# A change to a kernel

A Trainium2 kernel in raw Bass. Each change is traced through the code before it is run; then its result is given, and at the end why.

## The inputs

From the reference program:

~~~python
D_MODEL = 1024
BATCH = 1
SEQ = 512
DEPTH = 1
DEC_BATCH = 8
DEC_SEQ = 4
PAST_LEN = 2048
PAGE_SIZE = 128
HEAD_DIM = 64
H_SB = 8
H_DIL = 8
D_SB = H_SB * HEAD_DIM
D_DIL = H_DIL * HEAD_DIM
DIL_CONFIGS = ((128, 1), (512, 4), (2048, 16))
DIL_SPAN = 128
WIN_MAX = 2048
Q_BLOCK = 128
ROPE_THETA = 10000.0
SB_BIAS_INIT = -6.0
PEER_HEADS = 8
PEER_NKEYS = 128
PEER_N = PEER_NKEYS * PEER_NKEYS
PEER_DKEY = 256
PEER_TOPK = 16
PEER_TOKEN_BLOCK = 256
DN_ALPHA = (2.0 * DEPTH) ** 0.25
DN_BETA = (8.0 * DEPTH) ** -0.25
LN_EPS = 1e-5
kernel_name = 'hybrid_stickbreak_dilated_peer_step'
_drawn_inputs = setup_inputs
def setup_inputs(seed: int = 0) -> dict:
    key = jax.random.key(seed)
    ks = jax.random.split(key, 20)
    n_pages = PAST_LEN // PAGE_SIZE
    n_used = DEC_BATCH * n_pages
    n_pool = n_used + n_used // 4
    page_table = jax.random.permutation(ks[0], n_pool)[:n_used].reshape(DEC_BATCH, n_pages).astype(jnp.int32)
    n_buf = min(WIN_MAX, PAST_LEN)
    d_in = 3 * D_SB + 3 * D_DIL
    col_scale = jnp.concatenate([jnp.ones((2 * D_SB,)), jnp.full((D_SB,), DN_BETA),
                                 jnp.ones((2 * D_DIL,)), jnp.full((D_DIL,), DN_BETA)])
    w_in = jax.random.normal(ks[1], (D_MODEL, d_in), jnp.float32) * (D_MODEL ** -0.5) * col_scale[None, :]
    w_out = jax.random.normal(ks[2], (D_SB + D_DIL, D_MODEL), jnp.float32) * ((D_SB + D_DIL) ** -0.5) * DN_BETA
    return {
        'x_prompt': jax.random.normal(ks[3], (BATCH, SEQ, D_MODEL), jnp.float32),
        'x_sample': jax.random.normal(ks[4], (DEC_BATCH, DEC_SEQ, D_MODEL), jnp.float32),
        'cache_k_sb': jax.random.normal(ks[5], (n_pool, PAGE_SIZE, H_SB, HEAD_DIM), jnp.float32),
        'cache_v_sb': jax.random.normal(ks[6], (n_pool, PAGE_SIZE, H_SB, HEAD_DIM), jnp.float32) * DN_BETA,
        'page_table': page_table,
        'state_k_win': jax.random.normal(ks[7], (DEC_BATCH, n_buf, H_DIL, HEAD_DIM), jnp.float32),
        'state_v_win': jax.random.normal(ks[8], (DEC_BATCH, n_buf, H_DIL, HEAD_DIM), jnp.float32) * DN_BETA,
        'w_in': w_in,
        'w_out': w_out,
        'sb_logit_bias': SB_BIAS_INIT + 0.1 * jax.random.normal(ks[17], (H_SB,), jnp.float32),
        'ln1_g': 1.0 + 0.02 * jax.random.normal(ks[9], (D_MODEL,), jnp.float32),
        'ln1_b': 0.02 * jax.random.normal(ks[10], (D_MODEL,), jnp.float32),
        'peer_wq': jax.random.normal(ks[11], (D_MODEL, PEER_HEADS * PEER_DKEY), jnp.float32) * (D_MODEL ** -0.5),
        'peer_subkeys': jax.random.normal(ks[12], (2, PEER_NKEYS, PEER_DKEY // 2), jnp.float32) * ((PEER_DKEY // 2) ** -0.5),
        'peer_u': jax.random.normal(ks[13], (PEER_N, D_MODEL), jnp.float32) * (D_MODEL ** -0.5),
        'peer_v': jax.random.normal(ks[14], (PEER_N, D_MODEL), jnp.float32) * DN_BETA,
        'ln2_g': 1.0 + 0.02 * jax.random.normal(ks[15], (D_MODEL,), jnp.float32),
        'ln2_b': 0.02 * jax.random.normal(ks[16], (D_MODEL,), jnp.float32),
    }
def setup_inputs(seed=0):
    import zlib
    import numpy as np
    out = dict(_drawn_inputs(seed))
    spreads = {}
    factors = {'sb_logit_bias': 8.0, 'ln2_g': 2.86, 'ln2_b': 2.857}
    for name, (base, spread) in spreads.items():
        noise = np.random.default_rng([zlib.crc32(name.encode()), seed]).standard_normal(out[name].shape)
        drawn = base * np.exp(spread * noise) if base else spread * noise
        out[name] = jnp.asarray(drawn.astype(out[name].dtype))
    for name, factor in factors.items():
        out[name] = (out[name] * factor).astype(out[name].dtype)
    return out
~~~

## The kernel

This version passes the check below. Parts that the changes do not touch are left out, as marked.

~~~python
from contextlib import ExitStack
import numpy as np
import concourse.bass as bass
from concourse import mybir
F32 = mybir.dt.float32
F32R = mybir.dt.float32r
BF16 = mybir.dt.bfloat16
I32 = mybir.dt.int32
U32 = mybir.dt.uint32
ALU = mybir.AluOpType
ACT = mybir.ActivationFunctionType
AX_X = mybir.AxisListType.X
# ... lines 13 to 16 left out
DB, DT = 8, 4
NS = DB * DT
# ... lines 19 to 30 left out
TK = 16
# ... lines 32 to 57 left out
ATTENTION = 2 * NT * DH + 2 * (H + NPAIR) * NS + NPAIR * DB * 2 * DT
# ... lines 59 to 64 left out
def constants():
    r = np.arange(P)
    ident = np.eye(P, dtype=np.float32)
    tri = (r[:, None] >= r[None, :]).astype(np.float32)
    ones = np.ones((P, P), np.float32)
    diag = np.where(r[None, :] > r[:, None], 0.0, NEG)
    iota = np.broadcast_to(r, (P, P))
    square = np.concatenate([ident, tri, ones, diag, iota], axis=1).astype(np.float32)
    def log_count(dist):
        count = ((dist >= 0) & (dist <= SPAN)).astype(np.int64)
        for dil in DILS[1:]:
            count = count + ((dist >= 0) & (dist % dil == 0) & (dist <= SPAN * dil))
        return np.where(count > 0, np.log(np.maximum(count, 1)) / SCALE, NEG)
    q = np.arange(SEQ)
    prompt = log_count(q[:, None] - q[None, :]).reshape(NT - 1, P, SEQ).transpose(1, 0, 2)
    near = WIN - NEAR * P + np.arange(NEAR * P)
    g = np.arange(FAR * P)
    far = 16 * (g // 4) + g % 4
    t = np.arange(DT)
    rows = WIN + np.tile(t, P // DT)
    window = log_count(rows[:, None] - np.concatenate([near, far])[None, :])
    s = np.arange(NS)
    fresh = log_count(rows[:, None, None] - (WIN + s % DT)[None, None, :])
    own = (s // DT)[None, None, :] == np.arange(DB)[None, :, None]
    fresh = np.where(own, np.broadcast_to(fresh, (P, DB, NS)), NEG)
    new = np.where((s[:, None] // DT == np.arange(DB)[None, :])[:, :, None]
                   & ((s % DT)[:, None, None] < np.tile(t, H)[None, None, :]), 0.0, NEG)
    pos = np.zeros((NT, P), np.float32)
    pos[:4] = np.arange(SEQ).reshape(4, P)
    pos[4, :NS] = PAST + s % DT
    inv = np.float32(10000.0) ** (-np.arange(HD // 2, dtype=np.float32) / np.float32(HD // 2))
    ang = (pos[:, :, None] * inv[None, None, :]).astype(np.float32).transpose(1, 0, 2)
    f = lambda a: np.ascontiguousarray(a.astype(np.float32))
    return {
        "square": f(square),
        "count_prompt": f(prompt.reshape(P, -1)),
        "count_window": f(window),
        "count_fresh": f(fresh.reshape(P, -1)),
        "mask_new": f(new.reshape(NS, -1)),
        "cosine": f(np.cos(ang).reshape(P, -1)),
        "sine": f(np.sin(ang).reshape(P, -1)),
    }
class Steps:
    def __init__(self, eng, sem):
        self.eng, self.sem, self.base, self.n = eng, sem, 0, 0
    def do(self, ins):
        ins.then_inc(self.sem, 1)
        self.n += 1
    def wait(self, back=0):
        self.eng.wait_ge(self.sem, self.base + (self.n - back))
    def link(self, ins):
        self.do(ins)
        self.wait()
    def enter(self, i, per_turn):
        self.start, self.per_turn = self.n, per_turn
        self.base = i * per_turn
    def leave(self, turns):
        assert self.n - self.start == self.per_turn, (self.n - self.start, self.per_turn)
        self.base, self.n = 0, self.start + turns * self.per_turn
def build(nc, x_prompt, x_sample, cache_k_sb, cache_v_sb, page_table, state_k_win, state_v_win,
          w_in, w_out, sb_logit_bias, ln1_g, ln1_b, peer_wq, peer_subkeys, peer_u, peer_v, ln2_g, ln2_b,
          square, count_prompt, count_window, count_fresh, mask_new, cosine, sine,
          y_prompt, y_sample, k_sb_prompt, v_sb_prompt, k_sb_sample, v_sb_sample,
          k_win_prompt, v_win_prompt, k_win_sample, v_win_sample):
    with ExitStack() as ctx:
        kept = ctx.enter_context(nc.sbuf_tensor("kept", [P, KEPT], F32))
        pages_sb = ctx.enter_context(nc.sbuf_tensor("pages_sb", [1, DB * PAGES], I32))
        psum = ctx.enter_context(nc.psum_tensor("psum", [P, 8 * BANK], F32))
        gates_dram = nc.dram_tensor("gates_dram", [NCHUNK, P, NK * CHUNK], F32).ap()
        gelu_dram = nc.dram_tensor("gelu_dram", [SETS, P, ND], F32).ap()
        made = {}
        AGAIN = {"early_in_0": "dl_out_scaled", "early_in_1": "dl_scores", "early_turned": "dl_turn",
                 "early_copied": "dl_turned", "early_hidden": "o_t_copied", "early_gelu": "o_t_ready",
                 "early_out_0": "x_prompt_in", "early_out_1": "counts_in",
                 "dw_rows": "dl_neg", "dw_rows_turned": "dl_inverse", "vw_in": "dl_out",
                 "sample_scores": "tail_cleared", "sample_rows_in": "square_in",
                 "pick_made": "proj_copied", "best_less": "sb_scores", "gate_exp": "sb_weights",
                 "ijg_ready": "qk_copied_dve", "ijg_turn": "q_copied_act", "ijg_turned": "staged_cleared",
                 "dotted": "x_high", "added": "x_low", "rows_gelu": "proj_ready", "rows_gated": "qk_ready",
                 "u_rows_in_0": "sample_apart", "u_rows_in_1": "sb_logits", "u_rows_in_2": "x_t_ready",
# ... lines 145 to 151 stand in the diff
                made[name] = ctx.enter_context(nc.semaphore(name))
            return made[name]
        place, era, era_tensor = [0], ExitStack(), [None]
        def take_in(stack, name, cols):
            era_tensor[0] = stack.enter_context(nc.sbuf_tensor(name, [P, cols], F32)), cols, place[0]
        def open_era(name, cols):
            era.close()
            place[0] = KEPT
            take_in(era, name, cols)
        def take(cols, at=None):
            if at is not None:
                place[0] = at
            o = place[0]
            place[0] = o + cols
            if place[0] <= KEPT:
                return kept[:, o:o + cols]
            tensor, size, base = era_tensor[0]
            assert o >= base and place[0] <= base + size, (o, place[0], base, size)
            return tensor[:, o - base:o - base + cols]
        def bank(b, n=1):
            return psum[:, b * BANK:(b + n) * BANK]
        x_nat = take(NT * D).rearrange("p (t d) -> p t d", t=NT)
        sq = take(5 * P)
        ident, tri, ones, diag, iota = (sq[:, i * P:(i + 1) * P] for i in range(5))
        small = take(384)
        o_t = take(KD * NP).rearrange("p (c n) -> p c n", c=KD)
        ERA = place[0]
        assert ERA == KEPT
        open_era("attention", ATTENTION)
        v_n = {k: take(NT * DH).rearrange("p (t d) -> p t d", t=NT) for k in ("sb", "dil")}
        q_s = {k: take(H * NS).rearrange("p (h s) -> p h s", h=H) for k in ("sb", "dil")}
        k_s = {k: take(NPAIR * NS).rearrange("p (c s) -> p c s", c=NPAIR) for k in ("sb", "dil")}
        q_wide = take(NPAIR * DB * 2 * DT).rearrange("p (c b n) -> p c b n", c=NPAIR, b=DB)
        SAMPLE = place[0]
        assert SAMPLE == KEPT + ATTENTION
        work_era = ExitStack()
        take_in(work_era, "prompt", ALL_COLUMNS - SAMPLE - PROJ_R)
        q_z = {k: take(H * N).rearrange("p (h n) -> p h n", h=H) for k in ("sb", "dil")}
        k_t = {k: take(NPAIR * N).rearrange("p (c n) -> p c n", c=NPAIR) for k in ("sb", "dil")}
        WORK = place[0]
        over = sem("stage_over")
        WITHOUT_POOL = (1, 4)
        stage = {}
        def end_stage(eng):
            name = eng.engine
            stage[name] = stage.get(name, 0) + 1
            if eng is nc.gpsimd and stage[name] in WITHOUT_POOL:
                return
            eng.drain().then_inc(over, 1)
            eng.wait_ge(over, 5 * stage[name] - len([n for n in WITHOUT_POOL if n <= stage[name]]))
        def clear_semaphores(sp):
            for name in AGAIN.values():
                sp.sem_clear(sem(name))
            sp.drain().then_inc(sem("cleared"), 1)
        def await_cleared(eng):
            eng.wait_ge(sem("cleared"), 1)
        programs = {"sp": [], "pe": [], "act": [], "dve": [], "pool": []}
        def part(engine):
            return programs[engine].append
        steps = {}
        def own_steps(eng, name):
            if name not in steps:
                steps[name] = Steps(eng, sem(f"{name}_step"))
            return steps[name]
        WC = DH // 2
        w_sb = [take(KD // 2 * WC, WORK + e * KD // 2 * WC).rearrange("p (k c) -> p k c", c=WC) for e in range(2)]
        proj_tensor = work_era.enter_context(nc.sbuf_tensor("projection_parts", [P, PROJ_R], F32R))
        x_r = proj_tensor[:, 0:2 * KD * N].rearrange("p (s k n) -> p s k n", s=2, k=KD)
        w_in_r = [proj_tensor[:, 2 * KD * (N + e * WC):2 * KD * (N + (e + 1) * WC)].rearrange("p (s k c) -> p s k c", s=2, k=KD)
               for e in range(2)]
        rope_a = take(NT * H * 32, WORK + KD * WC)
        rope_b = take(NT * H * 32, ERA - KD * NP)
        cos_sb, sin_sb = take(NT * 32), take(NT * 32)
        staged = [v_n["dil"], take(NT * DH).rearrange("p (t c) -> p t c", t=NT)]
        assert place[0] <= ERA
        GROUPS = ("q_sb", "k_sb", "q_dil", "k_dil", "v_sb", "v_dil")
        COLUMN = {"q_sb": 0, "k_sb": 1, "v_sb": 2, "q_dil": 3, "k_dil": 4, "v_dil": 5}
        x_rows = x_prompt.rearrange("b (t p) d -> p (b t) d", p=P)
        xs_rows = x_sample.rearrange("b t d -> (b t) d")
        w_in_g = w_in.rearrange("(e k p) (g c) -> g e p k c", e=2, p=P, c=WC)
        NG_IN = 2 * len(GROUPS)
        X_IN = ("x_prompt_in", "x_in_1", "x_in_2", "x_in_3", "small_in")
        def rows_of(t):
            return P if t < NT - 1 else NS
        def proj_out(c, half, t):
            kind = GROUPS[c].split("_")[1]
            to = v_n[kind] if GROUPS[c][0] == "v" else staged[c % 2]
            return to[0:rows_of(t), t, half * WC:(half + 1) * WC]
# ... lines 240 to 256 left out
        def _(pool):
            def rows_out(tile, prompt, sample, name, ready, value):
# ... lines 259 to 262 left out
                else:
                    for b in range(DB):
# ... lines 265 to 277 left out
            pool.wait_ge(sem("k_dil_out"), (1 + DB) * 16)
# ... lines 279 to 375 left out
        def _(dve):
# ... lines 377 to 380 left out
            for kind in ("sb", "dil"):
                halves = q_z[kind].rearrange("p (c e) n -> p c e n", e=2)
                dve.memset(halves[64:128, :, 0, :], 0.0).then_inc(sem("staged_cleared"), 1)
                dve.memset(halves[0:64, :, 1, :], 0.0).then_inc(sem("staged_cleared"), 1)
            def qk_copy(c):
                kind = GROUPS[c].split("_")[1]
                for t in range(NT):
                    v = 5 * c + t
                    dve.wait_ge(sem("qk_ready"), v + 1)
                    r = rows_of(t)
                    src = bank(4 + v % 4).rearrange("p (c n) -> p c n", c=NPAIR)[:, :, 0:r]
                    if GROUPS[c][0] == "k":
                        dve.tensor_copy(k_t[kind][:, :, t * P:t * P + r], src).then_inc(sem("qk_copied_dve"), 1)
                    else:
                        to = q_z[kind].rearrange("p (c e) n -> p c e n", e=2)
                        dve.tensor_copy(to[64:128, :, 1, t * P:t * P + r], src[64:128]).then_inc(sem("qk_copied_dve"), 1)
            st = own_steps(dve, "dve")
            def rope(c):
                dve.wait_ge(sem("proj_copied"), 10 * c + 10)
                x = staged[c % 2].rearrange("p t (h e d) -> p t h e d", e=2, d=32)
                x1, x2 = x[:, :, :, 0, :], x[:, :, :, 1, :]
                ta, tb = (a.rearrange("p (t h d) -> p t h d", t=NT, h=H) for a in (rope_a, rope_b))
                cos, sin = (a.rearrange("p (t o d) -> p t o d", t=NT, o=1).to_broadcast([P, NT, H, 32])
                            for a in (cos_sb, sin_sb))
                st.do(dve.tensor_tensor(ta, x1, cos, ALU.mult))
                st.link(dve.tensor_tensor(tb, x2, sin, ALU.mult))
                st.do(dve.tensor_tensor(rope_a, rope_a, rope_b, ALU.subtract))
                st.link(dve.tensor_tensor(x1, x1, sin, ALU.mult))
                st.link(dve.tensor_tensor(tb, x2, cos, ALU.mult))
                st.link(dve.tensor_tensor(x2, x1, tb, ALU.add))
                dve.tensor_copy(x1, ta).then_inc(sem("roped"), 1)
            def w_low(g):
                if g < NG_IN:
                    for e in range(2):
                        dve.wait_ge(sem("w_high"), 2 * g + e + 1)
                        ks = slice(4 * e, 4 * e + 4)
                        dve.tensor_tensor(w_in_r[g % 2][:, 1, ks, :], w_sb[e], w_in_r[g % 2][:, 0, ks, :], ALU.subtract)\
                            .then_inc(sem("w_low"), 1)
            for u in range(2 * NT):
                dve.wait_ge(sem("x_high"), u + 1)
                ks, cols = slice(4 * (u % 2), 4 * (u % 2) + 4), slice(u // 2 * P, u // 2 * P + rows_of(u // 2))
                dve.tensor_tensor(x_r[:, 1, ks, cols], bank(u % 4).rearrange("p (k n) -> p k n", k=4)[:, :, 0:rows_of(u // 2)],
                                  x_r[:, 0, ks, cols], ALU.subtract).then_inc(sem("x_low"), 1)
            w_low(0)
            w_low(1)
            dve.wait_ge(sem("angles_in"), 2 * 16)
            for c in range(5):
                w_low(2 * c + 2)
                w_low(2 * c + 3)
                if c >= 1:
                    qk_copy(c - 1)
                if c in (2, 3):
                    rope(c)
            dve.wait_ge(sem("q_copied_act"), 10)
            dve.wait_ge(sem("qk_copied_dve"), 20)
            dve.wait_ge(sem("roped"), 2)
            for kind in ("sb", "dil"):
                dve.tensor_copy(q_s[kind], q_z[kind][:, :, SEQ:N]).then_inc(sem("sample_apart"), 1)
                dve.tensor_copy(k_s[kind], k_t[kind][:, :, SEQ:N]).then_inc(sem("sample_apart"), 1)
            dve.wait_ge(sem("sample_apart"), 4)
            for pair in range(NPAIR):
                for e in range(2):
                    h = 2 * pair + e
                    dve.tensor_copy(q_wide[:, pair, :, e * DT:(e + 1) * DT],
                                    q_s["dil"][:, h, :].rearrange("p (b t) -> p b t", t=DT))
        for engine in programs:
            programs[engine].append(end_stage)
        KB = SEQ // P
        AT = (0, 512, 1024, 896)
        WIDE = 1280
        work_era.close()
        place[0] = SAMPLE
        take_in(work_era, "prompt_attention", ALL_COLUMNS - SAMPLE)
        place[0] = WORK
        sb_z = [take(WIDE) for _ in range(3)]
        sb_e = [take(WIDE) for _ in range(2)]
        sb_p = [take(WIDE) for _ in range(2)]
        o_nat = take(4 * D).rearrange("p (t d) -> p t d", t=4)
        counts = take(4 * SEQ).rearrange("p (t k) -> p t k", t=4)
        kw_first = take(NW * DH, ALL_COLUMNS - NW * DH).rearrange("p (m c) -> p m c", m=NW)
# ... lines 461 to 474 stand in the diff
        far_rows = [a.rearrange("b (m g s) h d -> b m g s (h d)", g=32, s=16) for a in (state_k_win, state_v_win)]
        def window(sp, b, x, to, name):
            sp.dma_start(to[:, 0:NEAR, :], near_rows[x][bass.ds(b, 1), :, WIN // P - NEAR:WIN // P, :]
                         .rearrange("o p m c -> (o p) m c")).then_inc(sem(name), 16)
            for m in range(FAR):
                sp.dma_start(to[:, NEAR + m, :], far_rows[x][bass.ds(b, 1), m, :, 0:DT, :]
                             .rearrange("o g s c -> (o g) s c")).then_inc(sem(name), 16)
        @part("sp")
        def _(sp):
            sp.dma_start(bias, sb_logit_bias.rearrange("(o h) -> o h", o=1).to_broadcast([P, H]))\
              .then_inc(sem("counts_in"), 16)
            sp.dma_start(counts, count_prompt.rearrange("p (t k) -> p t k", t=4)).then_inc(sem("counts_in"), 16)
            window(sp, 0, 0, kw_first, "kw_in")
# ... lines 488 to 495 stand in the diff
        def _(pe):
            def scores(h):
                if h >= 1:
                    pe.wait_ge(sem("sb_logits"), h)
                for kb in range(KB):
                    r = region(kb)
                    pe.matmul(psum[:, r], lhsT=k_t["sb"][:, h // 2, kb * P:(kb + 1) * P],
                              rhs=q_z["sb"][:, h, kb * P:SEQ], start=True, stop=False)
                    last = pe.matmul(psum[:, r.start:r.start + P], lhsT=ident, rhs=diag, start=False, stop=True)
                last.then_inc(sem("sb_scores"), 1)
            def weigh(h):
                pe.wait_ge(sem("sb_weights"), h + 1)
                if h >= 2:
                    pe.wait_ge(sem("sb_out_copied"), h - 1)
                out = bank(6 + h % 2)
                for qb in range(KB):
                    for kb in range(qb + 1):
                        a = AT[kb] + (qb - kb) * P
                        last = pe.matmul(out[:, qb * HD:(qb + 1) * HD], lhsT=sb_z[h % 3][:, a:a + P],
                                         rhs=v_n["sb"][:, kb, h * HD:(h + 1) * HD], start=(kb == 0), stop=(kb == qb))
                last.then_inc(sem("sb_out"), 1)
            scores(0)
            for h in range(H):
                if h + 1 < H:
                    scores(h + 1)
                pe.wait_ge(sem("sb_softplus"), h + 1)
                if h >= 1:
                    pe.wait_ge(sem("sb_exponents"), h)
                sp_h = sb_p[h % 2]
                for kb in range(KB):
                    r = region(kb)
                    last = pe.matmul(bank(3, 3)[:, r], lhsT=tri, rhs=sp_h[:, r], start=True, stop=(kb == KB - 1))
                    for later in range(kb + 1, KB):
                        a = r.start + (later - kb) * P
                        last = pe.matmul(bank(3, 3)[:, a:r.stop], lhsT=ones, rhs=sp_h[:, region(later)],
                                         start=False, stop=(later == KB - 1))
                last.then_inc(sem("sb_sums"), 1)
                if h >= 1:
                    weigh(h - 1)
            weigh(H - 1)
        @part("act")
        def _(act):
            st = own_steps(act, "act")
            def log_part(h):
                e = sb_e[h % 2]
                act.wait_ge(sem("sb_logits"), h + 1)
                if h >= 2:
                    act.wait_ge(sem("sb_softplus"), h - 1)
                st.link(act.activation(e, sb_z[h % 3], ACT.Abs))
                st.link(act.activation(e, e, ACT.Exp, scale=-1.0))
                act.activation(e, e, ACT.Ln, bias=1.0).then_inc(sem("sb_log"), 1)
            def out(h):
                act.wait_ge(sem("sb_out"), h + 1)
# ... lines 549 to 554 stand in the diff
                    log_part(h + 1)
                act.wait_ge(sem("sb_exponents"), h + 1)
                act.activation(sb_z[h % 3], sb_z[h % 3], ACT.Exp).then_inc(sem("sb_weights"), 1)
                if h >= 1:
                    out(h - 1)
            out(H - 1)
        @part("dve")
        def _(dve):
            dve.wait_ge(sem("counts_in"), 2 * 16)
            def logits(h):
                dve.wait_ge(sem("sb_scores"), h + 1)
                if h >= 3:
                    dve.wait_ge(sem("sb_out"), h - 2)
                dve.tensor_scalar(sb_z[h % 3], psum[:, 0:WIDE], SCALE, bias[:, h:h + 1], ALU.mult, ALU.add)\
                    .then_inc(sem("sb_logits"), 1)
            def softplus(h):
                dve.wait_ge(sem("sb_log"), h + 1)
                dve.wait_ge(sem("sb_logits"), h + 1)
                if h >= 2:
                    dve.wait_ge(sem("sb_sums"), h - 1)
                dve.scalar_tensor_tensor(sb_p[h % 2], sb_z[h % 3], 0.0, sb_e[h % 2], ALU.max, ALU.add)\
                    .then_inc(sem("sb_softplus"), 1)
            logits(0)
            softplus(0)
            for h in range(H):
                if h + 1 < H:
                    logits(h + 1)
                dve.wait_ge(sem("sb_sums"), h + 1)
                dve.tensor_tensor(sb_z[h % 3], sb_z[h % 3], bank(3, 3)[:, 0:WIDE], ALU.subtract)\
                    .then_inc(sem("sb_exponents"), 1)
                if h + 1 < H:
                    softplus(h + 1)
        PT_AT = (0, 1, 3, 6)
        dl_p = [take(WIDE, WORK)] + [take(WIDE)]
        dl_t = [take(WIDE) for _ in range(2)]
        dl_max, dl_neg, dl_sum, dl_inv = ([small[:, 64 + 16 * i + 4 * e:68 + 16 * i + 4 * e] for e in range(2)]
                                          for i in range(4))
        assert place[0] <= WORK + 6 * WIDE
        @part("pe")
        def _(pe):
            def scores(h):
                if h >= 1:
                    pe.wait_ge(sem("dl_logits"), 4 * h)
                else:
                    pe.wait_ge(sem("sb_logits"), H)
                    pe.wait_ge(sem("sb_exponents"), H)
                for qb in range(KB):
                    last = pe.matmul(bank(qb)[:, 0:(qb + 1) * P], lhsT=q_z["dil"][:, h, qb * P:(qb + 1) * P],
                                     rhs=k_t["dil"][:, h // 2, 0:(qb + 1) * P], start=True, stop=True)
                last.then_inc(sem("dl_scores"), 1)
            def weigh(h):
                pe.wait_ge(sem("dl_turned"), h + 1)
                if h >= 1:
                    pe.wait_ge(sem("dl_out_scaled"), h)
                for qb in range(KB):
                    for kb in range(qb + 1):
                        a = (PT_AT[qb] + kb) * P
                        c = qb * HD
                        last = pe.matmul(bank(7)[:, c:c + HD], lhsT=dl_t[h % 2][:, a:a + P],
                                         rhs=v_n["dil"][:, kb, h * HD:(h + 1) * HD], start=(kb == 0), stop=(kb == qb))
                last.then_inc(sem("dl_out"), 1)
            scores(0)
            for h in range(H):
                if h + 1 < H:
                    scores(h + 1)
                pe.wait_ge(sem("dl_exp"), 4 * h + 4)
                if h >= 1:
                    pe.wait_ge(sem("dl_turned"), h)
                else:
                    pe.wait_ge(sem("sb_out_copied"), H)
                for j in range(10):
                    last = pe.transpose(bank(4, 3)[:, j * P:(j + 1) * P], dl_p[h % 2][:, j * P:(j + 1) * P], ident)
                last.then_inc(sem("dl_turn"), 1)
                if h >= 1:
                    weigh(h - 1)
            weigh(H - 1)
        @part("act")
        def _(act):
            def exps(h):
                act.wait_ge(sem("dl_neg"), h + 1)
# ... lines 635 to 648 left out
        def _(dve):
            dve.wait_ge(sem("counts_in"), 2 * 16)
# ... lines 651 to 694 left out
        def _(act):
            act.wait_ge(sem("k_dil_out"), (1 + DB) * 16)
# ... lines 697 to 703 left out
            programs[engine].append(clear_semaphores if engine == "sp" else await_cleared)
# ... lines 705 to 738 left out
        new_z, new_p = (take(DB * HT) for _ in range(2))
        new_e = ss_e[:, 0:DB * HT]
# ... lines 741 to 746 left out
        mask_sb = page_logits[:, 0:DB * HT]
# ... lines 748 to 754 left out
        fresh_sb = take(DB * NS)
# ... lines 756 to 766 left out
        def by_b(a):
            return a.rearrange("p (b n) -> p b n", b=DB)
# ... lines 769 to 774 left out
        def over_sequences(turn):
            for b in range(DB + 1):
                turn(b, b < DB, b >= 1)
        def more(b):
            return not (isinstance(b, int) and b >= DB - 1)
# ... lines 780 to 783 left out
        def _(sp):
# ... lines 785 to 787 left out
            for to, frm in ((row_g1, ln1_g), (row_b1, ln1_b)):
                sp.dma_start(to, to_rows(frm)).then_inc(sem("norms_in"), 16)
            def window_keys(b):
                sp.wait_ge(sem("kw_turned"), b + 1)
                window(sp, b, 0, kw, "kw_in")
# ... lines 793 to 801 left out
            def turn(b, pages):
                for s in range(PAGES):
                    if s < PAGES - K_SLOTS and pages:
                        keys(b, K_SLOTS + s)
                    if s >= PAGES - K_SLOTS and pages and not (isinstance(b, int) and b == DB - 1):
# ... lines 807 to 818 left out
            with sp.Fori(0, DB - 2) as i:
                turn(i + 1, True)
            turn(DB - 1, True)
            turn(DB, False)
        @part("pe")
        def _(pe):
# ... lines 825 to 833 left out
            out = by_b(bank(6)[0:NS, 0:DB * HT])
# ... lines 835 to 877 left out
            def turn_out(b):
                pe.wait_ge(sem("seq_rows"), b + 2)
                pe.wait_ge(sem("seq_stored"), 2 * b + 1)
                pe.wait_ge(sem("dw_stored"), 2 * min(b + 2, DB) + 1)
                pe.transpose(bank(4)[:, 0:P], pv_rows, ident).then_inc(sem("seq_turned"), 1)
            def turn_keys(b, m):
                if m == 0:
                    pe.wait_ge(sem("kw_in"), ON_FROM["kw_in"][1] + 64 * b + 64)
# ... lines 886 to 931 left out
            pe.matmul(bank(7)[:, 0:DB * HT], lhsT=tri, rhs=new_p, start=True, stop=True).then_inc(sem("new_sums"), 1)
# ... lines 933 to 979 left out
        def _(pool):
# ... lines 981 to 987 left out
            for b in range(DB + 1):
                if b < DB:
# ... lines 990 to 1058 left out
        def _(dve):
# ... lines 1060 to 1073 left out
            st.link(dve.tensor_tensor(by_b(mask_sb)[0:NS], by_b(mask_sb)[0:NS],
                                      flat_bias[0:NS].rearrange("p (o n) -> p o n", o=1).to_broadcast([NS, DB, HT]), ALU.add))
            dve.wait_ge(sem("new_scores"), 1)
            dve.scalar_tensor_tensor(new_z[0:NS], bank(6)[0:NS, 0:DB * HT], SCALE, mask_sb[0:NS], ALU.mult, ALU.add)\
# ... lines 1078 to 1143 left out
            dve.tensor_tensor(new_z[0:NS], new_z[0:NS], bank(7)[0:NS, 0:DB * HT], ALU.subtract)\
# ... lines 1145 to 1233 left out
        def _(sp):
            for to, frm in ((row_g, ln1_g), (row_b, ln1_b)):
                sp.dma_start(to, to_rows(frm)).then_inc(sem("norms_in"), 16)
# ... lines 1237 to 1240 left out
        def _(pool):
            for n in range(MOVED, 2 * DB):
                for piece in range(PIECES):
                    move_state(pool, n, piece, PIECES)
# ... lines 1245 to 1463 left out
        def top_k(dve, st, found, found_f, heads, turn):
# ... lines 1465 to 1484 left out
            at = found_at[:, 0:2 * n * TK].rearrange("p (a m) -> p a m", a=TK)
            for a in range(TK):
                index = found_f[:, :, :, a].rearrange("p e (h o) -> p e h o", o=1).to_broadcast([P, 2, heads, TK])
                st.do(dve.scalar_tensor_tensor(at[:, a, :].rearrange("p (e h k) -> p e h k", e=2, h=heads),
                                               digit_f[:, :, 0:n].rearrange("p e (h k) -> p e h k", h=heads),
                                               float(a), index, ALU.is_equal, ALU.mult))
            for half in (8, 4, 2):
                st.wait()
                st.do(dve.tensor_tensor(at[:, 0:half, :], at[:, 0:half, :], at[:, half:2 * half, :], ALU.add))
            st.wait()
            st.do(dve.tensor_tensor(ijg[:, 0:2, 0:n], at[:, 0, :].rearrange("p (e m) -> p e m", e=2),
                                    at[:, 1, :].rearrange("p (e m) -> p e m", e=2), ALU.add))
# ... lines 1497 to 1504 left out
        QUARTER = CHUNK // 4
# ... lines 1506 to 1604 left out
        def _(pe):
# ... lines 1606 to 1639 left out
            def chunk(c, e):
                if c % TILE_CHUNKS == 0:
                    pe.wait_ge(sem("ijg_turned"), min(c // TILE_CHUNKS + 2, NTD))
                for half in range(2):
                    pe.wait_ge(sem("hot_ready"), 4 * c + 2 * half + 2)
                    for q in range(2 * half, 2 * half + 2):
                        r = 4 * c + q
                        pe.wait_ge(sem("table_copied"), r + 1)
                        for n in range(QUARTER):
                            at = q % 2 * QUARTER + n
                            last = pe.matmul(bank(2 * (r % 3) + n // 4)[:, n % 4 * NK:(n % 4 + 1) * NK],
                                             lhsT=hot_j[half][:, at, :], rhs=hot_i[half][:, at, :], start=True, stop=True)
# ... lines 1652 to 1734 left out
        def over_turns(eng, body):
            body(0)
            with eng.Fori(0, SETS // 2 - 2) as i:
# ... lines 1738 to 1742 left out
        def _(sp):
# ... lines 1744 to 1747 left out
            def load(turn):
                for k in range(2 * SET):
# ... lines 1750 to 1765 left out
                    if isinstance(turn, int) and turn == 0 and k == SET:
                        for to, frm in ((row_g2, ln2_g), (row_b2, ln2_b)):
                            sp.dma_start(to, to_rows(frm)).then_inc(sem("norms_in"), 16)
# ... lines 1769 to 1947 left out
                if not (isinstance(q, int) and q == 0 and p == 0):
                    dve.wait_ge(sem("added"), PLACES * q + p)
                dve.scalar_tensor_tensor(y, v_rows[p], dots_act[:, p:p + 1], y, ALU.mult, ALU.add).then_inc(sem("added"), 1)
            u_low(0, 0, 0)
            u_low(0, 0, 1)
            dve.wait_ge(sem("early_turned"), 2 * SETS)
            dve.memset(y_t, 0.0).then_inc(sem("f_cleared"), 1)
            dve.memset(y_s, 0.0).then_inc(sem("f_cleared"), 1)
            dve.tensor_tensor(pick, ident[:, 0:NS], ident[:, NS:2 * NS], ALU.add).then_inc(sem("pick_made"), 1)
            for g in range(2, GROUP):
                dve.wait_ge(sem("pick_made"), g - 1)
                dve.tensor_tensor(pick, pick, ident[:, g * NS:(g + 1) * NS], ALU.add).then_inc(sem("pick_made"), 1)
            dve.wait_ge(sem("f_cleared"), 2)
            dve.wait_ge(sem("sample_rows_in"), GROUP * 16)
            def blocks(turn):
                for k in range(2 * SET):
                    x = 2 * SET * turn + k
                    s, q, r = k % 2, 2 * turn + k // SET, k % SET
                    first = isinstance(turn, int) and turn == 0 and k < SET
                    second = isinstance(turn, int) and turn == 0 and k >= SET
                    final = isinstance(turn, int) and turn == SETS // 2 - 1 and k >= SET
                    full = is_full(k) and not is_last(turn, k)
                    f, e = FULL * turn + full_of(k), full_of(k) % 2
                    if full:
                        u_low(f + 1, 1 - e, 0)
                    if r in (1, 2) and not first and not second:
                        add(q, r + 1)
                    gate(x, turn, k)
                    if full:
                        u_low(f + 1, 1 - e, 1)
                    weight_low(x, s, k)
                    v_low(x, s)
                    if first:
                        for p in ((0, 1), (2, 3, 4), (), ())[r]:
                            dot(0, p)
                    if second and r == 0:
                        for p in (1, 2, 3, 4):
                            dot(1, p)
                    if r == (2 if first else 1 if second else 0):
                        rows_gate(q)
                        add(q, 0)
                        add(q, 1)
                    if (first and r == 3) or (second and r == 2):
                        add(q, 2)
                        add(q, 3)
                    if r == (2 if final else 3):
                        add(q, 4)
                    if not final:
                        for p in (AHEAD_FIRST if first else AHEAD_SECOND if second else AHEAD)[r]:
                            dot(q + 1, p)
            over_turns(dve, blocks)
        LAST_ORDER = (NTD, NT - 1) + tuple(range(NTD))
        y_rows = y_prompt.rearrange("b (t p) d -> t (b p) d", p=P)
        @part("act")
        def _(act):
            for i, t in enumerate(LAST_ORDER):
                r = rows_of(t)
                act.wait_ge(sem("variance"), NT + i + 1)
                act.activation(deviation[0:r], mean_var[0:r, 1:2], ACT.Sqrt, bias=eps[0:r]).then_inc(sem("deviation"), 1)
        @part("dve")
        def _(dve):
            st = own_steps(dve, "dve")
            dve.wait_ge(sem("norms_in"), 6 * 16)
            dve.wait_ge(sem("added"), PLACES * SETS)
            for i, t in enumerate(LAST_ORDER):
                r = rows_of(t)
                if t == NT - 1:
                    dve.wait_ge(sem("f_turned"), 1)
                if t < NTD:
                    dve.wait_ge(sem("y_tile"), t + 1)
                f = y_t if t == NTD else bank(2 * t if t < NTD else 6, 2)[0:r]
                dve.scalar_tensor_tensor(x_nat[0:r, t, :], x_nat[0:r, t, :], ALPHA, f, ALU.mult, ALU.add).then_inc(sem("residual"), 1)
                dve.wait_ge(sem("residual"), NT + 3 + i + 1)
                layer_norm(dve, st, x_nat[0:r, t, :], row_g2, row_b2, NT + i + 1, r)
        @part("sp")
        def _(sp):
            for i, t in enumerate(LAST_ORDER):
                sp.wait_ge(sem("normed"), NT + i + 1)
                to = y_rows[t] if t < 4 else y_sample.rearrange("b t d -> (b t) d")
                sp.dma_start(to, x_nat[0:rows_of(t), t, :]).then_inc(sem("y_out"), 16)
# ... lines 2028 to 2034 stand in the diff
                p(eng)
        @block.sync
        def _(eng):
            run(programs["sp"], eng)
        @block.tensor
        def _(eng):
            run(programs["pe"], eng)
        @block.scalar
        def _(eng):
            run(programs["act"], eng)
        @block.vector
        def _(eng):
            run(programs["dve"], eng)
        @block.gpsimd
        def _(eng):
            run(programs["pool"], eng)
_INS = ["x_prompt", "x_sample", "cache_k_sb", "cache_v_sb", "page_table", "state_k_win", "state_v_win",
        "w_in", "w_out", "sb_logit_bias", "ln1_g", "ln1_b", "peer_wq", "peer_subkeys", "peer_u", "peer_v",
        "ln2_g", "ln2_b"]
_OUTS = [(1, SEQ, D), (DB, DT, D), (1, SEQ // P, P, H, HD), (1, SEQ // P, P, H, HD), (DB, DT, H, HD),
         (DB, DT, H, HD), (1, SEQ, H, HD), (1, SEQ, H, HD), (DB, WIN, H, HD), (DB, WIN, H, HD)]
def kernel(**inputs):
    import numpy as _np
    import concourse.bacc as _bacc
    from concourse.bass_utils import run_bass_kernel_spmd as _run
    nc = _bacc.Bacc("TRN2", target_bir_lowering=False, num_devices=1)
    given = {name: _np.ascontiguousarray(inputs[name]) for name in _INS}
    given.update(constants())
    arrays, args = {}, []
    for name, a in given.items():
        arrays[f"in_{name}_dram"] = a
        args.append(nc.dram_tensor(f"in_{name}_dram", a.shape, mybir.dt.from_np(a.dtype), kind="ExternalInput").ap())
    for i, shape in enumerate(_OUTS):
        args.append(nc.dram_tensor(f"out_{i}_dram", shape, F32, kind="ExternalOutput").ap())
    build(nc, *args)
    r = _run(nc, [arrays], core_ids=[0])
    return tuple(r.results[0][f"out_{i}_dram"] for i in range(len(_OUTS)))
~~~

## The check

Each version is built for the chip and then run in the instruction-level simulator with its race detector on. The run must end, and the outputs must be finite and agree with the reference within bounds. A version can fail by a data race, a semaphore race, a deadlock, NaN or inf, wrong values, a read of memory that it has not written, or a refusal by the build. The simulator fills memory that was never written with NaN and refuses most reads of bytes that still belong to an earlier tile. The race detector takes semaphore waits and drains, with what follows from them, as order. Queue order serves between TensorE's matmuls and transposes, except in the row-tile case below; on another engine it does not order a compute instruction's write after an earlier compute instruction's read, whatever the distance. It also counts as data races, when nothing orders them, two engines on one PSUM bank and 32-partition quadrant, reads included; two matmuls from different row tiles of one tiling mode into one bank and quadrant; and two Pool instructions in which different Q7 cores both read or both write the same 16 partitions, the cores being counted from each operand's start partition. A wait on an engine's compute instruction covers its earlier compute instructions. Most reads of SBUF or PSUM bytes last written under another tensor's name are refused, padding included.

## Change 1, to the kernel above

~~~diff
--- before.py
+++ after.py
@@ -145,7 +145,7 @@
                  "u_rows_in_3": "angles_in", "u_rows_in_4": "roped", "v_rows_in_0": "sb_exponents",
                  "v_rows_in_1": "sb_log", "v_rows_in_2": "sb_out", "v_rows_in_3": "sb_out_copied",
                  "v_rows_in_4": "sb_softplus", "gates_in_0": "sb_sums", "gates_in_1": "dl_exp"}
-        ON_FROM = {"kw_in": ("x_in_1", 16)}
+        ON_FROM = {"kw_in": ("x_in_1", 16), "first_moved": ("x_in_2", 16)}
         def sem(name):
             name = AGAIN.get(name, ON_FROM.get(name, (name, 0))[0])
             if name not in made:
@@ -461,14 +461,14 @@
         bias = small[:, 0:8]
         bias_ht = small[:, 8:40].rearrange("p (h t) -> p h t", h=H)
         MOVED, PIECES, STRIDE = 7, 4, 73
-        def move_state(pool, n, piece=0, pieces=1):
+        def move_state(eng, n, piece=0, pieces=1, moved="window_moved"):
             b = n // 2
             to, frm = ((k_win_sample, state_k_win), (v_win_sample, state_v_win))[n % 2]
             size = (WIN - DT) // pieces
             at = piece * size
-            pool.dma_start(to[b].rearrange("w h d -> w (h d)")[at:at + size, :].rearrange("(a g) c -> g a c", a=STRIDE),
+            eng.dma_start(to[b].rearrange("w h d -> w (h d)")[at:at + size, :].rearrange("(a g) c -> g a c", a=STRIDE),
                            frm[b].rearrange("w h d -> w (h d)")[DT + at:DT + at + size, :].rearrange("(a g) c -> g a c", a=STRIDE))\
-                .then_inc(sem("window_moved"), 16)
+                .then_inc(sem(moved), 16)
         def region(kb):
             return slice(AT[kb], AT[kb] + SEQ - kb * P)
         near_rows = [a.rearrange("b (m p) h d -> b p m (h d)", p=P) for a in (state_k_win, state_v_win)]
@@ -488,8 +488,6 @@
         @part("pool")
         def _(pool):
             pool.wait_ge(sem("counts_in"), 2 * 16)
-            for n in range(MOVED):
-                move_state(pool, n)
             pool.wait_ge(sem("v_sb_out"), 2 * 16)
             pool.wait_ge(sem("v_dil_out"), (1 + DB) * 16)
         @part("pe")
@@ -549,6 +547,8 @@
                 act.activation(o_nat[:, :, h * HD:(h + 1) * HD],
                                bank(6 + h % 2)[:, 0:KB * HD].rearrange("p (t d) -> p t d", t=KB), ACT.Copy)\
                     .then_inc(sem("sb_out_copied"), 1)
+            for n in range(MOVED):
+                move_state(act, n, moved="first_moved")
             log_part(0)
             for h in range(H):
                 if h + 1 < H:
@@ -2028,7 +2028,8 @@
         @part("sp")
         def _(sp):
             sp.wait_ge(sem("y_out"), NT * 16)
-            sp.wait_ge(sem("window_moved"), (MOVED + (2 * DB - MOVED) * PIECES) * 16)
+            sp.wait_ge(sem("first_moved"), ON_FROM["first_moved"][1] + MOVED * 16)
+            sp.wait_ge(sem("window_moved"), (2 * DB - MOVED) * PIECES * 16)
         block = ctx.enter_context(nc.Block())
         def run(parts, eng):
             for p in parts:
~~~

### Trace

1. Hunks in order.
 - `ON_FROM` gains `"first_moved": ("x_in_2", 16)`, a new alias for semaphore `x_in_2`.
 - `move_state` takes `eng` and `moved`. The access patterns are unchanged, and the increment goes to `sem(moved)`.
 - The Pool part of attention loses its `MOVED` = 7 calls (n = 0..6) and keeps its three waits.
 - The Activation part of attention issues those seven DMAs before `log_part(0)`, counting on `first_moved`.
 - The final SP part waits for `first_moved` at 16 + 7*16 = 128 and for `window_moved` at (16 - 7)*4*16 = 576. The old single value was (7 + 36)*16 = 688.

2. Name resolution. `sem("first_moved")` evaluates `AGAIN.get(name, ON_FROM.get(name, (name, 0))[0])`. `first_moved` is not a key of `AGAIN`, so the result is `"x_in_2"`, already in `made` or created there. No extra hardware semaphore is taken. `ON_FROM["first_moved"][1]` is 16, so the last wait is for 128 on `x_in_2`.

3. Can a clear wipe the count? `clear_semaphores` clears only `AGAIN.values()`. Reading the list, it holds `x_prompt_in`, `x_high`, `x_low`, `x_t_ready`, `counts_in` and many more, but neither `x_in_2` nor `window_moved`. If a clear ran while the moves were in flight it would not touch either count. The total of 128 survives to the end.

4. Is the base really 16? `X_IN` names one semaphore per token tile: `x_prompt_in`, `x_in_1`, `x_in_2`, `x_in_3`, `small_in`. The loading lines are among those left out. One DMA per tile gives 16, and `kw_in` already treats `x_in_1`, a sibling in that tuple, as holding 16. The PE wait in `turn_keys` uses `ON_FROM["kw_in"][1] + 64 * b + 64`, and that is exact only with such a base. Tile 2 has the same 128 rows as tile 1. A base below 16 would hang and a base above it would let the last wait pass early; the printed lines give no sign of either.

5. Can a new increment meet an old wait on `x_in_2`? The old waits belong to projection, where tile 2 is consumed. The Activation part with the moves is appended after the loop `programs[engine].append(end_stage)`. In `end_stage`, the first stage has PE, ACT, DVE and SP each do `eng.drain().then_inc(over, 1)` and then wait for 5*1 - 1 = 4. So ACT issues the first move only when those four have passed everything in stage one, including waits on `x_in_2`. Pool skips this barrier because 1 is in `WITHOUT_POOL`. The Pool waits printed for that stage are on outputs such as `k_dil_out`; its remaining stage-one lines are left out, and an input-tile wait there is not visible. The SP increment was completed before whichever engine used tile 2 passed its wait, and that engine then drained. On the shown lines, the old use ends before the new one begins.

6. Seven DMAs share one semaphore. The Trainium skill's DMA page warns that an intermediate value can be met by completions of a later DMA. Here nobody waits for 32, 48 and so on; the only printed wait is 128, the full sum of 16 + 112. Each of the seven contributes exactly 16, so 128 needs every engine share of every move. An intermediate wait would be unsafe, but none is printed.

7. Values on the other semaphore. The later Pool loop is `for n in range(MOVED, 2 * DB)` with `for piece in range(PIECES)`: n = 7, 8, .., 15, nine values, four pieces, 36 DMAs, 576. It calls `move_state(pool, n, piece, PIECES)`, so `moved` defaults to `window_moved`. First trip: n=7, piece 0 reaches 16 at completion. Last: n=15, piece 3 brings 576. The final wait matches exactly, where 688 would have hung. Any wait on `window_moved` in omitted lines cannot be judged; the printed ones are only this one.

8. Is the DMA legal from Activation? Source and destination are both float32 DRAM, with no cast, accumulate or transpose. Those are the features that tie a DMA to a queue, so the hardware generator is allowed. The shape is (WIN - DT) = 2044 = 73*28, so g=28, a=73, c=512. Runs are 512*4 = 2048 bytes, last dimension contiguous. The slowest dimension is 28 on both sides, giving k = 14, so 2*73 = 146 runs per engine if each run is one descriptor. That is far below 65,535. The sequencer writes the remaining 2, so the increment still totals 16.

9. Do the writes collide with anything? Moves n=0..6 go to `to[b]` rows 0..2043 for b = 0..3 (K for 0..3, V for 0..2). Pool later covers V of b=3 and both of b=4..7. Those sets are disjoint. The fresh rows of `k_win_sample` belong at 2044..2047, the four new tokens; their DMA lines are left out, but the range of the moves ends at `at + size` = 2044, exclusive on the destination. The source rows 4..2047 of `state_k_win` are only read, by `window` as well. Between these DMA reads of DRAM no order is needed, and the data is an external input, written before the kernel.

10. What did the old place provide? Pool issued the moves after `pool.wait_ge(sem("counts_in"), 2 * 16)`; ACT now issues them without that wait. `counts_in` guards `bias` and `counts` in SBUF, and the moves touch neither. The retained Pool wait is still reachable: SP makes two `counts_in` increments in its attention part. The two `v_*_out` waits do not depend on the moves, since they are on other semaphores. Pool therefore reaches its stage-two barrier at least as freely as before.

11. Neighbours on ACT. After the seven issues comes `log_part(0)`, whose first wait is `sb_logits` >= 1, supplied by DVE from PE scores. None of these depends on ACT progress beyond stage one. The moves themselves carry no wait, so no cycle arises. `st` of ACT is not involved: the DMAs increment `x_in_2`, so `self.n` stays matched to `act_step`. A drain at the next `end_stage` is not relied on for DMA completion.

12. End of kernel. SP waits `y_out`, then 128, then 576. All 16 state copies are covered, seven by the first value and nine by the second. A state copy would be incomplete only if one of these were short, and both are exact on the base of step 4.

13. Weighing. No certain fault appears on the printed lines. The riskiest new use is the second life of `x_in_2`, raised by DMAs from the Activation queue after its first life; it is closed by `eng.wait_ge(over, ...)` in `end_stage` together with the absence of `x_in_2` from `AGAIN`. What remains is unseen waits on `window_moved` or further uses of `x_in_2`. The forecast is that the version passes.

Verdict before the run: it passes the check (chance of passing: 86 in 100).

### Result

The version passed the check. It also gave the right result on a Trainium2 chip.

## Why change 1 passed

A near version failed with a semaphore race:

~~~text
SemaphoreRace: Pool (I-15103) increments semaphore 100:stage_over from 5 to 6 and is not ordered after SP (I-110)'s wait for it >= 4, which can be met by DVE (I-12039) (incremented it to 2), PE (I-3169) (incremented it to 3), Activation (I-10154) (incremented it to 4) and also by PE (I-3169) (incremented it to 3), Activation (I-10154) (incremented it to 4) and this update: on hardware the wait may pass after either.
~~~

From that version to this one:

~~~diff
--- before.py
+++ after.py
@@ -146,5 +146,5 @@
                  "v_rows_in_1": "sb_log", "v_rows_in_2": "sb_out", "v_rows_in_3": "sb_out_copied",
                  "v_rows_in_4": "sb_softplus", "gates_in_0": "sb_sums", "gates_in_1": "dl_exp"}
-        ON_FROM = {"kw_in": ("x_in_1", 16)}
+        ON_FROM = {"kw_in": ("x_in_1", 16), "first_moved": ("x_in_2", 16)}
         def sem(name):
             name = AGAIN.get(name, ON_FROM.get(name, (name, 0))[0])
@@ -462,5 +462,5 @@
         bias_ht = small[:, 8:40].rearrange("p (h t) -> p h t", h=H)
         MOVED, PIECES, STRIDE = 7, 4, 73
-        def move_state(eng, n, piece=0, pieces=1):
+        def move_state(eng, n, piece=0, pieces=1, moved="window_moved"):
             b = n // 2
             to, frm = ((k_win_sample, state_k_win), (v_win_sample, state_v_win))[n % 2]
@@ -469,5 +469,5 @@
             eng.dma_start(to[b].rearrange("w h d -> w (h d)")[at:at + size, :].rearrange("(a g) c -> g a c", a=STRIDE),
                            frm[b].rearrange("w h d -> w (h d)")[DT + at:DT + at + size, :].rearrange("(a g) c -> g a c", a=STRIDE))\
-                .then_inc(sem("window_moved"), 16)
+                .then_inc(sem(moved), 16)
         def region(kb):
             return slice(AT[kb], AT[kb] + SEQ - kb * P)
@@ -488,4 +488,5 @@
         @part("pool")
         def _(pool):
+            pool.wait_ge(sem("counts_in"), 2 * 16)
             pool.wait_ge(sem("v_sb_out"), 2 * 16)
             pool.wait_ge(sem("v_dil_out"), (1 + DB) * 16)
@@ -548,5 +549,5 @@
                     .then_inc(sem("sb_out_copied"), 1)
             for n in range(MOVED):
-                move_state(act, n)
+                move_state(act, n, moved="first_moved")
             log_part(0)
             for h in range(H):
@@ -2028,5 +2029,6 @@
         def _(sp):
             sp.wait_ge(sem("y_out"), NT * 16)
-            sp.wait_ge(sem("window_moved"), (MOVED + (2 * DB - MOVED) * PIECES) * 16)
+            sp.wait_ge(sem("first_moved"), ON_FROM["first_moved"][1] + MOVED * 16)
+            sp.wait_ge(sem("window_moved"), (2 * DB - MOVED) * PIECES * 16)
         block = ctx.enter_context(nc.Block())
         def run(parts, eng):
~~~

The easiest thing to break was the kept line `pool.wait_ge(sem("counts_in"), 2 * 16)`. Once the seven moves leave Pool it looks idle, since Pool touches neither `bias` nor `counts`.

Pool skips the first stage's barrier (`WITHOUT_POOL = (1, 4)`), while the other four engines wait for `stage_over` >= 4. Pool's first `stage_over` increment comes at the end of its attention part. It must not be able to serve as one of those four.

SP issues the two `counts_in` DMAs after its own `eng.wait_ge(over, ...)` for 4. Waiting for 32 therefore puts Pool behind SP's wait, and so behind all four increments; the other engines' waits for 4 can then be met only by those.

The near version lacked this line. Only `v_sb_out` and `v_dil_out` held Pool, and these are likely raised by Pool's own first-stage output DMAs (those lines are partly left out). They order Pool neither after SP's wait nor after all the increments that it counts. The message names the pair: Pool I-15103, from 5 to 6, against SP I-110's wait for >= 4.

The observed order was harmless; the missing order is the fault. The deciding rule, that a wait must not be open to different increments, comes from the message. The switch to `first_moved` is not named by the message.

The trace in hindsight. The forecast was right, but the decisive protection was missed. Step 10 handled the kept `counts_in` wait only as reachable and as guarding `bias` and `counts`. Step 5 noted that Pool skips the first barrier but did not ask whether Pool's next increment could meet that barrier's wait for 4. Step 13 ranked the second life of `x_in_2` as the main risk. Recounted, 128, 576, k = 14 and 146 runs hold. The pass and the right chip result settle the base of 16 that step 4 inferred from left-out lines, and the doubts over unseen waits in steps 5 and 7.

To carry over. When work is moved off an engine that skips a stage barrier, check whether each wait left beside it also orders that engine's next increment of the shared barrier semaphore after the waits of the skipped stage or after the increments that they count, even if it guards no data there.
